# A change to a kernel

A Trainium2 kernel in Tile. Each change is traced through the code before it is run; then its result is given, and at the end why.

## The inputs

From the reference program:

~~~python
D_MODEL = 2048
BATCH = 1
SEQ = 256
DEPTH = 2
C_A = 512
H_B = 16
HEAD_DIM = 64
C_B = H_B * HEAD_DIM
C_C = 512
POOL_WINDOWS = (2, 4, 8, 16)
N_POOL_GROUPS = len(POOL_WINDOWS)
C_G = C_C // N_POOL_GROUPS
MIX_WIDTH = C_A + C_B + C_C
IN_WIDTH = 2 * C_A + 3 * C_B + C_C
CONV_WIDTH = 31
CONV_HALF = CONV_WIDTH // 2
DILATED_PATTERNS = ((128, 1), (512, 4), (2048, 16))
ATTN_BLOCK = 64
ROT_DIM = HEAD_DIM // 4
ROPE_THETA = 500000.0
FFN_HIDDEN = int(math.ceil((8 * D_MODEL / 3) / 256) * 256)
EPS = 1e-6
NEG = -1e30
kernel_name = "hybrid_conv_dilatedattn_pool_encoder"
_drawn_inputs = setup_inputs
def setup_inputs(seed: int = 0) -> dict:
    key = jax.random.key(seed)
    ks = jax.random.split(key, 20)
    f32 = jnp.float32
    def nrm(k, shape, scale):
        return jax.random.normal(k, shape, f32) * scale
    def gain(k, shape):
        return 1.0 + 0.05 * jax.random.normal(k, shape, f32)
    return {
        "x": jax.random.normal(ks[0], (BATCH, SEQ, D_MODEL), f32),
        "w_in": nrm(ks[1], (DEPTH, D_MODEL, IN_WIDTH), D_MODEL ** -0.5),
        "conv_w": nrm(ks[2], (DEPTH, CONV_WIDTH, C_A), CONV_WIDTH ** -0.5),
        "conv_b": nrm(ks[3], (DEPTH, C_A), 0.02),
        "conv_ln_g": gain(ks[4], (DEPTH, C_A)),
        "conv_ln_b": nrm(ks[5], (DEPTH, C_A), 0.02),
        "pool_w": nrm(ks[6], (DEPTH, N_POOL_GROUPS, C_G, C_G), C_G ** -0.5),
        "pool_scale": gain(ks[7], (DEPTH, C_C)),
        "g_mix": gain(ks[8], (DEPTH, MIX_WIDTH)),
        "w_out": nrm(ks[9], (DEPTH, MIX_WIDTH, D_MODEL), MIX_WIDTH ** -0.5),
        "g_pre_mix": gain(ks[10], (DEPTH, D_MODEL)),
        "g_post_mix": gain(ks[11], (DEPTH, D_MODEL)),
        "g_pre_ffn": gain(ks[12], (DEPTH, D_MODEL)),
        "g_post_ffn": gain(ks[13], (DEPTH, D_MODEL)),
        "w_gate": nrm(ks[14], (DEPTH, D_MODEL, FFN_HIDDEN), D_MODEL ** -0.5),
        "w_up": nrm(ks[15], (DEPTH, D_MODEL, FFN_HIDDEN), D_MODEL ** -0.5),
        "w_down": nrm(ks[16], (DEPTH, FFN_HIDDEN, D_MODEL), FFN_HIDDEN ** -0.5),
    }
def setup_inputs(seed=0):
    import zlib
    import numpy as np
    out = dict(_drawn_inputs(seed))
    spreads = {}
    factors = {'conv_ln_b': 4.083}
    for name, (base, spread) in spreads.items():
        noise = np.random.default_rng([zlib.crc32(name.encode()), seed]).standard_normal(out[name].shape)
        drawn = base * np.exp(spread * noise) if base else spread * noise
        out[name] = __import__('jax').numpy.asarray(drawn.astype(out[name].dtype))
    for name, factor in factors.items():
        out[name] = (out[name] * factor).astype(out[name].dtype)
    return out
~~~

## The kernel

This version passes the check below.

~~~python
from contextlib import ExitStack
import concourse.bass as bass
import concourse.tile as tile
from concourse import mybir
from concourse._compat import with_exitstack
F32 = mybir.dt.float32
F32R = mybir.dt.float32r
AF = mybir.ActivationFunctionType
ALU = mybir.AluOpType
AX = mybir.AxisListType
P = 128
S = 256
NT = S // P
D = 2048
KD = D // P
DEPTH = 2
C_A = 512
C_B = 1024
HALF_B = C_B // 2
HD = 64
ROT = 16
NHH = HALF_B // HD
FFN = 5632
CW = 31
CPAD = CW // 2
EPS = 1e-6
NB = 512
WIN_POOL = (2, 4, 8, 16)
LAG = 4
AHEAD = 3
RING = 8
RAW = 5
WARM = 3
@with_exitstack
def hybrid_encoder_kernel(
    ctx: ExitStack,
    tc: tile.TileContext,
    x, w_in, conv_w, conv_b, conv_ln_g, conv_ln_b, pool_w, pool_scale, g_mix,
    w_out, g_pre_mix, g_post_mix, g_pre_ffn, g_post_ffn, w_gate, w_up, w_down,
    c_ident, c_mask, c_rope, c_pool, out,
):
    nc = tc.nc
    ctx.enter_context(tc.manual_schedule())
    cst = ctx.enter_context(tc.tile_pool(name="cst", bufs=1))
    xp = ctx.enter_context(tc.tile_pool(name="xp", bufs=1))
    s4 = ctx.enter_context(tc.tile_pool(name="s4", bufs=22))
    s2 = ctx.enter_context(tc.tile_pool(name="s2", bufs=4))
    sm = ctx.enter_context(tc.tile_pool(name="sm", bufs=4))
    rawp = ctx.enter_context(tc.tile_pool(name="rawp", bufs=RAW))
    hlp = ctx.enter_context(tc.tile_pool(name="hlp", bufs=RING))
    acc0 = ctx.enter_context(tc.tile_pool(name="acc0", bufs=2, space=bass.MemoryType.PSUM))
    acc1 = ctx.enter_context(tc.tile_pool(name="acc1", bufs=2, space=bass.MemoryType.PSUM))
    trp = ctx.enter_context(tc.tile_pool(name="trp", bufs=2, space=bass.MemoryType.PSUM))
    scp = ctx.enter_context(tc.tile_pool(name="scp", bufs=1, space=bass.MemoryType.PSUM))
    pop = ctx.enter_context(tc.tile_pool(name="pop", bufs=1, space=bass.MemoryType.PSUM))
    accp = (acc0, acc1)
    class Job:
        def __init__(self, w, c0, kts, stat, done):
            self.w, self.c0, self.kts, self.stat, self.done = w, c0, kts, stat, done
            self.ps = [None, None]
    groups = []
    segments = []
    def add_jobs(jobs):
        for job in jobs:
            n = len(job.kts)
            for i in range(0, n, 2):
                groups.append((job, i))
    raw_t = {}
    hl_t = {}
    ptr = {"dma": 0, "prep": 0}
    def emit_dma(g):
        job, i = groups[g]
        k0 = job.kts[i][0]
        assert job.kts[i + 1][0] == k0 + 1
        t = rawp.tile([P, 2, NB], F32, tag="raw", name="raw")
        nc.sync.dma_start(
            t,
            job.w[k0 * P : (k0 + 2) * P, job.c0 : job.c0 + NB].rearrange(
                "(k p) n -> p k n", p=P
            ),
        )
        raw_t[g] = t
    def emit_prep(g):
        raw = raw_t.pop(g)
        hl = hlp.tile([P, 2, 2, NB], F32R, tag="hl", name="hl")
        if g == 0:
            nc.vector.tensor_copy(hl[:, 0], raw)
        else:
            nc.scalar.activation(hl[:, 0], raw, AF.Copy)
        nc.vector.tensor_tensor(hl[:, 1], raw, hl[:, 0].bitcast(F32), ALU.subtract)
        hl_t[g] = hl
    def pump(limit, tail):
        while ptr["prep"] < min(limit, len(groups)) and ptr["prep"] < tail + RING:
            while ptr["dma"] < min(ptr["prep"] + RAW, len(groups)):
                emit_dma(ptr["dma"])
                ptr["dma"] += 1
            emit_prep(ptr["prep"])
            ptr["prep"] += 1
    def emit_mm(g, t):
        job, i = groups[g]
        n = len(job.kts)
        if i == 0:
            job.ps[t] = accp[t].tile([P, NB], F32, tag=f"acc{t}", name=f"acc{t}")
        ps = job.ps[t]
        hl = hl_t[g]
        for j in range(2):
            xh, xl = job.stat(t, job.kts[i + j][1])
            first = i + j == 0
            last = i + j == n - 1
            nc.tensor.matmul(ps, xh, hl[:, 0, j], start=first, stop=False)
            nc.tensor.matmul(ps, xh, hl[:, 1, j], start=False, stop=False)
            nc.tensor.matmul(ps, xl, hl[:, 0, j], start=False, stop=last)
        if t == 1:
            hl_t.pop(g)
        if i + 2 >= n:
            job.ps[t] = None
            job.done(t, ps)
    tasks = []
    clock = {"step": 0}
    def spawn(gen, delay=0):
        tasks.append([clock["step"] + delay, gen])
    def run_tasks():
        i = 0
        while i < len(tasks):
            due, gen = tasks[i]
            if due <= clock["step"]:
                try:
                    w = next(gen)
                    tasks[i][0] = clock["step"] + (w or 1)
                except StopIteration:
                    tasks.pop(i)
                    continue
            i += 1
        clock["step"] += 1
    def rsqrt_mean(ss, n, cols, name):
        tot = ss
        if cols > 1:
            tot = sm.tile([P, 1], F32, tag="tot", name="tot")
            nc.vector.tensor_reduce(tot, ss, AX.X, ALU.add)
        ms = sm.tile([P, 1], F32, tag="ms", name="ms")
        nc.gpsimd.tensor_scalar(ms, tot, 1.0 / n, EPS, ALU.mult, ALU.add)
        rs = sm.tile([P, 1], F32, tag=name, name=name)
        nc.gpsimd.tensor_tensor(rs, ms, half_neg, ALU.pow)
        return rs
    def sumsq(dst, src):
        junk = s2.tile([P, NB], mybir.dt.bfloat16, tag="junk", name="junk", bufs=1)
        nc.scalar.activation(junk, src, AF.Square, accum_out=dst)
    def transpose4(srcs, dst, gcol):
        pst = trp.tile([P, 4, P], F32, tag="tr", name="tr")
        for j in range(4):
            nc.tensor.transpose(pst[:, j], srcs[j], ident)
        if gcol is None:
            nc.scalar.activation(dst[:, 0], pst, AF.Copy)
            nc.vector.tensor_tensor(dst[:, 1], pst, dst[:, 0].bitcast(F32), ALU.subtract)
        else:
            for j in range(4):
                g = gT[:, gcol + j : gcol + j + 1]
                nc.scalar.activation(dst[:, 0, j], pst[:, j], AF.Copy, scale=g)
            for j in range(4):
                g = gT[:, gcol + j : gcol + j + 1]
                nc.vector.scalar_tensor_tensor(
                    dst[:, 1, j], pst[:, j], g, dst[:, 0, j].bitcast(F32),
                    ALU.mult, ALU.subtract,
                )
    def blocks4(ap):
        return [ap[:, j * P : (j + 1) * P] for j in range(4)]
    def hl_tile(name):
        return s4.tile([P, 2, 4, P], F32R, tag="s4", name=name)
    def buf4(name, shape=(P, NT, NB)):
        return s4.tile(list(shape), F32, tag="s4", name=name)
    xT = {}
    yT = {}
    fT = {}
    rs_in = {}
    def stat_of(store):
        def stat(t, k):
            tl = store[t, k // 4]
            return tl[:, 0, k % 4], tl[:, 1, k % 4]
        return stat
    def xT_first(t, b):
        d = hl_tile("xT")
        transpose4(blocks4(xt[t, b]), d, 4 * b)
        xT[t, b] = d
    outs = {}
    oss = {}
    gpost = {}
    gpre = {}
    xg = {}
    def load_gain(src, l, dst):
        for h in range(2):
            g = s4.tile([P, 2, NB], F32, tag="s4", name="gain")
            nc.sync.dma_start(
                g, src[l, h * 1024 : (h + 1) * 1024].rearrange("(a n) -> a n", a=2)
                .partition_broadcast(P)
            )
            dst[h] = g
    def out_chunk_final(t, n):
        o = outs[n][:, t]
        if n == 0:
            oss[t] = sm.tile([P, 4], F32, tag=f"oss{t}", name="oss")
        sumsq(oss[t][:, n : n + 1], o)
        if n < 3:
            gain_chunk(t, n)
    def gain_chunk(t, n, eng=nc.gpsimd):
        o = outs[n][:, t]
        eng.tensor_tensor(o, o, gpost[n // 2][:, n % 2], ALU.mult)
    rs_post = {}
    def residual_scale(t):
        rs_post[t] = rsqrt_mean(oss[t], D, 4, f"rsp{t}")
    def x_update(t, n):
        nc.vector.scalar_tensor_tensor(
            xt[t, n], outs[n][:, t], rs_post[t], xt[t, n], ALU.mult, ALU.add
        )
    def x_gain(t, n, eng):
        g = s2.tile([P, NB], F32, tag="s2", name="xg")
        eng.tensor_tensor(g, xt[t, n], gpre[n // 2][:, n % 2], ALU.mult)
        xg[t, n] = g
    def x_store(t, n):
        nc.sync.dma_start(
            out[0, t * P : (t + 1) * P, n * NB : (n + 1) * NB], xt[t, n]
        )
    def xT_next(t, n):
        d = hl_tile("xT")
        transpose4(blocks4(xg.pop((t, n))), d, None)
        xT[t, n] = d
    ssx = {}
    def pre_sumsq(t, ns):
        if 0 in ns:
            ssx[t] = sm.tile([P, 4], F32, tag="ssx", name="ssx")
        for n in ns:
            sumsq(ssx[t][:, n : n + 1], xt[t, n])
    def pre_scale(t):
        ss = ssx[t]
        rs_in[t] = rsqrt_mean(ss, D, 4, f"rsin{t}")
    def mixer_jobs(l):
        st = {}
        bc = {}
        def load_layer():
            lnp = s4.tile([P, 2, NB], F32, tag="s4", name="lnp")
            nc.sync.dma_start(lnp[:, 0], conv_ln_g[l].partition_broadcast(P))
            nc.sync.dma_start(lnp[:, 1], conv_ln_b[l].partition_broadcast(P))
            pq = s4.tile([P, 2, NB], F32, tag="s4", name="pq")
            psc = pq[:, 0]
            nc.sync.dma_start(psc, pool_scale[l].partition_broadcast(P))
            pw = pq[:, 1].rearrange("p (g d) -> p g d", g=4)
            nc.sync.dma_start(pw, pool_w[l].rearrange("g c d -> c g d"))
            pm = []
            for t in range(NT):
                m = s4.tile([P, 4, S], F32, tag="s4", name="pm")
                nc.sync.dma_start(m, c_pool[:, t * P : (t + 1) * P].rearrange("g p s -> p g s"))
                pm.append(m)
            bc.update(lnp=lnp, psc=psc, pw=pw, pm=pm)
        def gate_done(t, ps):
            if t == 0:
                st["sig"] = buf4("sig")
            nc.scalar.activation(st["sig"][:, t], ps, AF.Sigmoid, scale=rs_in[t])
        def a_done(t, ps):
            if t == 0:
                st["h"] = buf4("h")
                st["hT"] = buf4("hT", (P, 4, S))
            nc.vector.scalar_tensor_tensor(
                st["h"][:, t], ps, rs_in[t], st["sig"][:, t], ALU.mult, ALU.mult
            )
            spawn(a_transpose(t), 2)
        def a_transpose(t):
            pst = trp.tile([P, 4, P], F32, tag="tr", name="tr")
            for j in range(4):
                nc.tensor.transpose(pst[:, j], st["h"][:, t, j * P : (j + 1) * P], ident)
            nc.scalar.activation(
                st["hT"][:, :, t * P : (t + 1) * P], pst, AF.Copy
            )
            if t == NT - 1:
                spawn(conv_task(), 1)
            return
            yield
        def conv_task():
            acc = buf4("cacc", (P, 4, S))
            n = 0
            for k in [CPAD] + [k for k in range(CW) if k != CPAD]:
                lo, hi = max(0, CPAD - k), min(S, S + CPAD - k)
                for c in range(4):
                    w = cwT[:, c, l * CW + k : l * CW + k + 1]
                    src = st["hT"][:, c, lo + k - CPAD : hi + k - CPAD]
                    if k == CPAD:
                        b = gT[:, G_CB + l * 4 + c : G_CB + l * 4 + c + 1]
                        nc.vector.tensor_scalar(acc[:, c], src, w, b, ALU.mult, ALU.add)
                    else:
                        nc.vector.scalar_tensor_tensor(
                            acc[:, c, lo:hi], src, w, acc[:, c, lo:hi], ALU.mult, ALU.add
                        )
                    n += 1
                    if n % 7 in (0, 3):
                        yield
            yA = buf4("yA")
            st["yA"] = yA
            for t in range(NT):
                yield 2
                pst = trp.tile([P, 4, P], F32, tag="tr", name="tr")
                for c in range(4):
                    nc.tensor.transpose(pst[:, c], acc[:, c, t * P : (t + 1) * P], ident)
                yield
                bs = sm.tile([P, 6], F32, tag="bs", name="bs")
                nc.vector.bn_stats(bs, pst.rearrange("p a b -> p (a b)"))
                mv = sm.tile([P, 2], F32, tag="mv", name="mv")
                nc.vector.bn_aggr(mv, bs)
                ve = sm.tile([P, 1], F32, tag="ve", name="ve")
                nc.gpsimd.tensor_scalar(ve, mv[:, 1:2], EPS, None, ALU.add)
                rstd = sm.tile([P, 1], F32, tag="rstd", name="rstd")
                nc.gpsimd.tensor_tensor(rstd, ve, half_neg, ALU.pow)
                yield
                y = yA[:, t]
                nc.vector.tensor_scalar(
                    y, pst.rearrange("p a b -> p (a b)"), mv[:, 0:1], rstd,
                    ALU.subtract, ALU.mult,
                )
                nc.gpsimd.tensor_tensor(y, y, bc["lnp"][:, 0], ALU.mult)
                nc.gpsimd.tensor_tensor(y, y, bc["lnp"][:, 1], ALU.add)
            yield 1
            for t in range(NT):
                nc.scalar.activation(yA[:, t], yA[:, t], AF.Silu)
            for t in range(NT):
                y = yA[:, t]
                ss = sm.tile([P, 1], F32, tag="ssA", name="ssA")
                sumsq(ss, y)
                rs = rsqrt_mean(ss, C_A, 1, "rsA")
                yield
                nc.scalar.activation(y, y, AF.Copy, scale=rs)
                yield
                d = hl_tile("yTA")
                transpose4(blocks4(y), d, G_MX + l * KD)
                yT[t, 0] = d
        def pool_done(t, ps):
            if t == 0:
                st["u"] = buf4("u")
            nc.scalar.activation(st["u"][:, t], ps, AF.Copy, scale=rs_in[t])
            if t == NT - 1:
                spawn(pool_task(), 2)
        def pool_task():
            pT = buf4("pT", (P, 4, S))
            for hf in range(2):
                pst = trp.tile([P, 2, S], F32, tag="tr", name="tr")
                for gi in range(2):
                    g = 2 * hf + gi
                    for t in range(NT):
                        nc.tensor.matmul(
                            pst[:, gi], st["u"][:, t, g * P : (g + 1) * P],
                            bc["pm"][t][:, g], start=t == 0, stop=t == NT - 1,
                        )
                nc.scalar.activation(pT[:, 2 * hf : 2 * hf + 2], pst, AF.Copy)
                yield
            yC = buf4("yC")
            yield
            for t in range(NT):
                pst = trp.tile([P, 4, P], F32, tag="tr", name="tr")
                for g in range(4):
                    nc.tensor.matmul(
                        pst[:, g], pT[:, g, t * P : (t + 1) * P], bc["pw"][:, g],
                        start=True, stop=True,
                    )
                y = yC[:, t]
                nc.vector.tensor_tensor(
                    y, pst.rearrange("p a b -> p (a b)"), bc["psc"], ALU.mult
                )
                ss = sm.tile([P, 1], F32, tag="ssC", name="ssC")
                sumsq(ss, y)
                rs = rsqrt_mean(ss, C_A, 1, "rsC")
                yield 2
                nc.scalar.activation(y, y, AF.Copy, scale=rs)
                yield
                d = hl_tile("yTC")
                transpose4(blocks4(y), d, G_MX + l * KD + 12)
                yT[t, 3] = d
        ysq = {}
        def qk_done(which, hf):
            def done(t, ps):
                if t == 0:
                    st[which, hf] = buf4(which)
                    st[which + "T", hf] = [
                        s4.tile([P, 4, S], F32R, tag="s4", name=which + "T") for _ in range(2)
                    ]
                z = st[which, hf][:, t]
                nc.scalar.activation(z, ps, AF.Copy, scale=rs_in[t])
                zr = z.rearrange("p (h e) -> p h e", e=HD)[:, :, :ROT]
                tab = sm.tile([P, 2, NHH, ROT], F32, tag="rtmp", name="rtmp", bufs=1)
                for c in range(2):
                    cb = rope[:, t, c].unsqueeze(1).to_broadcast([P, NHH, ROT])
                    nc.gpsimd.tensor_tensor(tab[:, c], zr, cb, ALU.mult)
                hr = ROT // 2
                nc.gpsimd.tensor_tensor(
                    zr[:, :, :hr], tab[:, 0, :, :hr], tab[:, 1, :, hr:], ALU.subtract
                )
                nc.gpsimd.tensor_tensor(
                    zr[:, :, hr:], tab[:, 0, :, hr:], tab[:, 1, :, :hr], ALU.add
                )
                spawn(qk_transpose(which, hf, t), 3)
            return done
        def qk_transpose(which, hf, t):
            pst = trp.tile([P, 4, P], F32, tag="tr", name="tr")
            for j in range(4):
                nc.tensor.transpose(
                    pst[:, j], st[which, hf][:, t, j * P : (j + 1) * P], ident
                )
            hi, lo = (a[:, :, t * P : (t + 1) * P] for a in st[which + "T", hf])
            nc.scalar.activation(hi, pst, AF.Copy)
            nc.vector.tensor_tensor(lo, pst, hi.bitcast(F32), ALU.subtract)
            return
            yield
        def v_done(hf):
            def done(t, ps):
                if t == 0:
                    st["v", hf] = buf4("v")
                nc.scalar.activation(st["v", hf][:, t], ps, AF.Copy, scale=rs_in[t])
            return done
        def head_task(hf, h):
            qT, kT, v = st["qT", hf], st["kT", hf], st["v", hf]
            pr, r0 = h // 2, (h % 2) * HD
            if h == 0:
                st["yB", hf] = buf4("yB")
            if h % 4 == 0:
                st["den", hf, h // 4] = sm.tile([P, NT, 4], F32, tag="den", name="den")
            den = st["den", hf, h // 4]
            sc = scp.tile([P, NT, S], F32, tag="sc", name="sc")
            pt = s2.tile([P, NT, S], F32, tag="s2", name="pt")
            mx = sm.tile([P, NT], F32, tag="mx", name="mx")
            for t in range(NT):
                for i, (a, b) in enumerate(((0, 0), (0, 1), (1, 0))):
                    nc.tensor.matmul(
                        sc[:, t], qT[a][r0 : r0 + HD, pr, t * P : (t + 1) * P],
                        kT[b][r0 : r0 + HD, pr], start=i == 0, stop=i == 2,
                    )
            for t in range(NT):
                nc.vector.tensor_tensor_reduce(
                    pt[:, t], sc[:, t], mask[:, t], 1.0, -3.0e38, ALU.add, ALU.max,
                    accum_out=mx[:, t : t + 1],
                )
            nmx = sm.tile([P, NT], F32, tag="nmx", name="nmx")
            nc.gpsimd.tensor_scalar(nmx, mx, -(HD ** -0.5), None, ALU.mult)
            yield
            for t in range(NT):
                nc.scalar.activation(
                    pt[:, t], pt[:, t], AF.Exp, bias=nmx[:, t : t + 1], scale=HD ** -0.5,
                    accum_out=den[:, t, h % 4 : h % 4 + 1],
                )
            yield
            pst = trp.tile([P, NT, S], F32, tag="tr", name="tr")
            for kt in range(NT):
                for t in range(NT):
                    nc.tensor.transpose(
                        pst[:, kt, t * P : (t + 1) * P], pt[:, t, kt * P : (kt + 1) * P], ident
                    )
            pT = s2.tile([P, NT, S], F32, tag="s2", name="pT")
            nc.scalar.activation(pT, pst, AF.Copy)
            yield 2
            if h % 4 == 0:
                st["po", hf] = pop.tile([P, NT, 4, HD], F32, tag="po", name="po")
            po = st["po", hf]
            for t in range(NT):
                for kt in range(NT):
                    nc.tensor.matmul(
                        po[:, t, h % 4], pT[:, kt, t * P : (t + 1) * P],
                        v[:, kt, h * HD : (h + 1) * HD], start=kt == 0, stop=kt == NT - 1,
                    )
            if h % 4 == 3:
                q4 = h // 4
                rden = sm.tile([P, NT, 4], F32, tag="rden", name="rden")
                nc.vector.reciprocal(rden, den)
                for t in range(NT):
                    nc.vector.tensor_tensor(
                        st["yB", hf][:, t, q4 * 256 : (q4 + 1) * 256].rearrange(
                            "p (h e) -> p h e", e=HD
                        ),
                        po[:, t],
                        rden[:, t].unsqueeze(2).to_broadcast([P, 4, HD]),
                        ALU.mult,
                    )
                if q4 == 1:
                    spawn(yB_task(hf), 2)
        def yB_task(hf):
            for t in range(NT):
                if hf == 0:
                    ysq[t] = sm.tile([P, 2], F32, tag=f"ysq{t}", name="ysq")
                y = st["yB", hf][:, t]
                sumsq(ysq[t][:, hf : hf + 1], y)
                d = hl_tile("yTB")
                transpose4(blocks4(y), d, G_MX + l * KD + 4 + 4 * hf)
                yT[t, 1 + hf] = d
                if hf == 1:
                    rs_b[t] = rsqrt_mean(ysq[t], C_B, 2, f"rsB{t}")
                yield
        rs_b = {}
        def attn_task(hf, pace):
            for h in range(NHH):
                spawn(head_task(hf, h))
                yield pace[h % len(pace)]
        def v_last(hf, pace):
            base = v_done(hf)
            def done(t, ps):
                base(t, ps)
                if t == NT - 1:
                    spawn(attn_task(hf, pace), 1)
            return done
        def k_last(hf, pace):
            base = qk_done("k", hf)
            def done(t, ps):
                base(t, ps)
                if t == NT - 1:
                    spawn(attn_task(hf, pace), 5)
            return done
        kin = [(k, k) for k in range(KD)]
        sx = stat_of(xT)
        q0, k0, v0, p0 = 1024, 2048, 3072, 4096
        wl = w_in[l]
        jobs = [
            Job(wl, C_A, kin, sx, gate_done),
            Job(wl, 0, kin, sx, a_done),
            Job(wl, p0, kin, sx, pool_done),
            Job(wl, q0, kin, sx, qk_done("q", 0)),
            Job(wl, k0, kin, sx, qk_done("k", 0)),
            Job(wl, v0, kin, sx, v_last(0, (2,))),
            Job(wl, q0 + HALF_B, kin, sx, qk_done("q", 1)),
            Job(wl, k0 + HALF_B, kin, sx, k_last(1, (1, 2))),
            Job(wl, v0 + HALF_B, kin, sx, v_done(1)),
        ]
        sy = stat_of(yT)
        def ac_done(n):
            def done(t, ps):
                if t == 0:
                    outs[n] = buf4("out")
                nc.scalar.activation(outs[n][:, t], ps, AF.Copy)
            return done
        def b_done(n):
            def done(t, ps):
                o = outs[n][:, t]
                nc.vector.scalar_tensor_tensor(o, ps, rs_b[t], o, ALU.mult, ALU.add)
                out_chunk_final(t, n)
            return done
        ac = [(k, k) for k in (12, 13, 14, 15, 0, 1, 2, 3)]
        bb = [(k, k) for k in range(4, 12)]
        for n in range(4):
            jobs.append(Job(w_out[l], n * NB, ac, sy, ac_done(n)))
        for n in range(4):
            jobs.append(Job(w_out[l], n * NB, bb, sy, b_done(n)))
        return jobs, load_layer
    def ffn_jobs(l):
        sx = stat_of(xT)
        kin = [(k, k) for k in range(KD)]
        sg = {}
        jobs = []
        parts = ((0, 1, 2, 3), (4, 5, 6, 7), (8, 9, 10))
        def gate_done(t, ps):
            sg[t] = s2.tile([P, NB], F32, tag="s2", name="sg")
            nc.scalar.activation(sg[t], ps, AF.Silu, scale=rs_in[t])
        def up_done(c):
            def done(t, ps):
                f = sg.pop(t)
                nc.vector.scalar_tensor_tensor(f, ps, rs_in[t], f, ALU.mult, ALU.mult)
                def tr():
                    d = hl_tile("fT")
                    transpose4(blocks4(f), d, None)
                    fT[t, c] = d
                    return
                    yield
                spawn(tr(), 1)
            return done
        def stat_f(c0):
            def stat(t, k):
                tl = fT[t, c0 + k // 4]
                return tl[:, 0, k % 4], tl[:, 1, k % 4]
            return stat
        def down_done(pi, n):
            def done(t, ps):
                if pi == 0 and t == 0:
                    outs[n] = buf4("out")
                o = outs[n][:, t]
                if pi == 0:
                    nc.scalar.activation(o, ps, AF.Copy)
                else:
                    nc.vector.tensor_tensor(o, ps, o, ALU.add)
                if pi == len(parts) - 1:
                    out_chunk_final(t, n)
            return done
        for pi, cs in enumerate(parts):
            for c in cs:
                jobs.append(Job(w_gate[l], c * NB, kin, sx, gate_done))
                jobs.append(Job(w_up[l], c * NB, kin, sx, up_done(c)))
            kts = [(cs[0] * 4 + k, k) for k in range(4 * len(cs))]
            for n in range(4):
                jobs.append(Job(w_down[l], n * NB, kts, stat_f(cs[0]), down_done(pi, n)))
        return jobs
    seg_info = []
    for l in range(DEPTH):
        jobs, load_layer = mixer_jobs(l)
        a = len(groups)
        add_jobs(jobs)
        seg_info.append(
            (a, len(groups), load_layer, (g_post_mix, l), (g_pre_ffn, l))
        )
        a = len(groups)
        add_jobs(ffn_jobs(l))
        nxt = (g_pre_mix, l + 1) if l + 1 < DEPTH else None
        seg_info.append((a, len(groups), None, (g_post_ffn, l), nxt))
    warm = s2.tile([P, NB], F32, tag="s2", name="warm")
    nc.vector.memset(warm, 0.0)
    tbl = cst.tile([P, 1], F32, name="tbl")
    nc.gpsimd.memset(tbl, 0.0)
    nc.scalar.activation(tbl, tbl, AF.Sigmoid)
    wps = scp.tile([P, NB], F32, tag="sc", name="wps")
    for i in range(WARM):
        nc.tensor.matmul(wps, warm[:, :P], warm, start=True, stop=True)
    half_neg = cst.tile([P, 1], F32, name="half_neg")
    nc.gpsimd.memset(half_neg, -0.5)
    xt = {}
    for t in range(NT):
        for n in range(4):
            xt[t, n] = xp.tile([P, NB], F32, tag=f"x{t}{n}", name=f"x{t}{n}")
    def load_x(t, n):
        nc.sync.dma_start(
            xt[t, n], x[0, t * P : (t + 1) * P, n * NB : (n + 1) * NB]
        )
    ident = cst.tile([P, P], F32, name="ident")
    g0row = s2.tile([P, P], F32, tag="s2", name="g0row")
    nc.sync.dma_start(ident, c_ident)
    nc.scalar.dma_start(g0row[:KD], g_pre_mix[0].rearrange("(k p) -> k p", p=P))
    for n in range(4):
        for t in range(NT):
            load_x(t, n)
            g = 2 * n + t
            if g < RAW:
                emit_dma(g)
    ptr["dma"] = RAW
    G_MX, G_CB, NG = KD, KD + DEPTH * KD, KD + DEPTH * KD + DEPTH * 4
    gT = cst.tile([P, NG], F32, name="gT")
    cwT = cst.tile([P, 4, DEPTH * CW], F32, name="cwT")
    mask = cst.tile([P, NT, S], F32, name="mask")
    rope = cst.tile([P, NT, 2, ROT], F32, name="rope")
    def setup_gains():
        pst = trp.tile([P, 4, P], F32, tag="tr", name="tr")
        nc.tensor.transpose(pst[:, 0, :KD], g0row[:KD], ident[:KD, :KD])
        nc.vector.tensor_copy(gT[:, :KD], pst[:, 0, :KD])
    rows = {}
    def load_setup():
        grow = s2.tile([P, P], F32, tag="s2", name="grow")
        cwrow = s2.tile([P, C_A], F32, tag="s2", name="cwrow")
        nc.sync.dma_start(grow[: DEPTH * KD], g_mix.rearrange("l (k p) -> (l k) p", p=P))
        nc.sync.dma_start(
            grow[DEPTH * KD : DEPTH * (KD + 4)], conv_b.rearrange("l (k p) -> (l k) p", p=P)
        )
        nc.sync.dma_start(cwrow[: DEPTH * CW], conv_w.rearrange("l k c -> (l k) c"))
        nc.sync.dma_start(rope, c_rope.rearrange("(t p) c r -> p t c r", p=P))
        nc.sync.dma_start(mask, c_mask.rearrange("(t p) k -> p t k", p=P))
        rows.update(grow=grow, cwrow=cwrow)
    def setup_rest():
        grow = rows["grow"]
        m = DEPTH * (KD + 4)
        pst = trp.tile([P, 4, P], F32, tag="tr", name="tr")
        nc.tensor.transpose(pst[:, 0, :m], grow[:m], ident[:m, :m])
        nc.vector.tensor_copy(gT[:, KD:NG], pst[:, 0, :m])
    def setup_conv():
        cwrow = rows["cwrow"]
        pst = trp.tile([P, 4, P], F32, tag="tr", name="tr")
        n = DEPTH * CW
        for c in range(4):
            nc.tensor.transpose(pst[:, c, :n], cwrow[:n, c * P : (c + 1) * P], ident[:n, :n])
        nc.vector.tensor_copy(cwT, pst[:, :, :n])
    setup_gains()
    for si, (g0, g1, load_layer, post, pre) in enumerate(seg_info):
        n = g1 - g0
        first_seg = si == 0
        last_seg = si == len(seg_info) - 1
        p1 = g0
        if first_seg:
            pump(g0 + 1, g0)
            xT_first(0, 0)
            xT_first(1, 0)
            pump(g0 + 2, g0)
        for s in range(n + LAG):
            t0 = g0 + s
            t1 = t0 - (1 if first_seg and s < 12 else LAG)
            if 7 <= s < n - 1:
                pump(t0 + 1 + AHEAD, p1)
            if s == n - 22:
                load_gain(*post, gpost)
                if pre is not None:
                    load_gain(*pre, gpre)
            if not last_seg and s == n + LAG - 1:
                xT_next(0, 0)
            if s < n:
                emit_mm(t0, 0)
            if s == n - 1:
                residual_scale(0)
            while p1 < g1 and p1 <= t1:
                emit_mm(p1, 1)
                p1 += 1
            if s == n - 1:
                if last_seg:
                    gain_chunk(0, 3, nc.vector)
                    for c in range(4):
                        x_update(0, c)
                        x_store(0, c)
                else:
                    gain_chunk(0, 3)
                    x_update(0, 0)
                    x_gain(0, 0, nc.vector)
                    x_update(0, 1)
                    x_gain(0, 1, nc.gpsimd)
                    x_update(0, 2)
                    x_gain(0, 2, nc.gpsimd)
                    pump(g1 + AHEAD, p1)
            if s == n + LAG - 1:
                if last_seg:
                    gain_chunk(1, 3, nc.vector)
                    residual_scale(1)
                    o = outs[2][:, 1]
                    nc.scalar.activation(o, o, AF.Copy, scale=rs_post[1])
                    nc.gpsimd.tensor_tensor(xt[1, 2], o, xt[1, 2], ALU.add)
                    for c in (0, 1, 3):
                        x_update(1, c)
                        x_store(1, c)
                    x_store(1, 2)
                else:
                    residual_scale(1)
                    x_update(0, 3)
                    gain_chunk(1, 3)
                    xT_next(0, 1)
            if first_seg:
                if s < 6:
                    xT_first(s % 2, s // 2 + 1)
                    pump(t0 + 3, p1)
                if s == 6:
                    pump(t0 + 4, p1)
                if s == 1:
                    load_setup()
                if s == 8:
                    setup_rest()
                if s == 10:
                    setup_conv()
                if s == 6:
                    pre_sumsq(0, range(4))
                    pre_scale(0)
                if s == 7:
                    pre_sumsq(1, range(4))
                    pre_scale(1)
            else:
                if s == 0:
                    x_update(1, 0)
                    x_gain(1, 0, nc.gpsimd)
                    x_gain(0, 3, nc.gpsimd)
                    pump(t0 + 4, p1)
                    xT_next(0, 2)
                if s == 1:
                    x_update(1, 1)
                    x_gain(1, 1, nc.gpsimd)
                    pump(t0 + 4, p1)
                if s == 2:
                    xT_next(1, 0)
                    x_update(1, 2)
                    x_gain(1, 2, nc.gpsimd)
                if s == 3:
                    xT_next(0, 3)
                    pump(t0 + 3, p1)
                    x_update(1, 3)
                    x_gain(1, 3, nc.gpsimd)
                if s in (4, 5, 6):
                    xT_next(1, s - 3)
                    pump(t0 + 3, p1)
                if s in (5, 6):
                    pre_sumsq(0, (2 * s - 10, 2 * s - 9))
                if s == 6:
                    pre_scale(0)
                if s in (8, 9):
                    pre_sumsq(1, (2 * s - 16, 2 * s - 15))
                if s == 9:
                    pre_scale(1)
            if load_layer is not None and s == 8:
                load_layer()
            run_tasks()
    assert not tasks
_INS = ["x", "w_in", "conv_w", "conv_b", "conv_ln_g", "conv_ln_b", "pool_w", "pool_scale",
        "g_mix", "w_out", "g_pre_mix", "g_post_mix", "g_pre_ffn", "g_post_ffn", "w_gate",
        "w_up", "w_down"]
_OUTS = [((1, 256, 2048), "float32")]
def _constants():
    import numpy as np
    ident = np.eye(P, dtype=np.float32)
    pos = np.arange(S)
    d = pos[None, :] - pos[:, None]
    cnt = (np.abs(d) <= 64).astype(np.int64) + (d % 4 == 0) + (d % 16 == 0)
    mask = np.where(cnt > 0, 8.0 * np.log(np.maximum(cnt, 1)), -1e30).astype(np.float32)
    half = ROT // 2
    inv = np.float32(500000.0) ** (-np.arange(0, ROT, 2, dtype=np.float32) / np.float32(ROT))
    ang = (pos.astype(np.float32)[:, None] * inv.astype(np.float32)[None, :]).astype(np.float32)
    rope = np.zeros((S, 2, ROT), np.float32)
    for i, f in enumerate((np.cos, np.sin)):
        rope[:, i, :half] = f(ang)
        rope[:, i, half:] = f(ang)
    pool = np.zeros((4, S, S), np.float32)
    for g, win in enumerate(WIN_POOL):
        for q in range(S):
            lo, hi = max(q - win // 2, 0), min(q + win - win // 2, S)
            pool[g, lo:hi, q] = 1.0 / (hi - lo)
            pool[g, q, q] -= 1.0
    return {"c_ident": ident, "c_mask": mask, "c_rope": rope, "c_pool": pool}
def kernel(**inputs):
    import numpy as _np
    import concourse.bacc as _bacc
    import concourse.tile as _tile
    from concourse import mybir as _mybir
    from concourse.bass_utils import run_bass_kernel_spmd as _run
    nc = _bacc.Bacc("TRN2", target_bir_lowering=False, num_devices=1)
    arrays, args = {}, []
    feeds = [(name, inputs[name]) for name in _INS] + list(_constants().items())
    for name, value in feeds:
        a = _np.ascontiguousarray(value)
        arrays[f"in_{name}_dram"] = a
        args.append(nc.dram_tensor(f"in_{name}_dram", a.shape, _mybir.dt.from_np(a.dtype), kind="ExternalInput").ap())
    for i, (shape, dtype) in enumerate(_OUTS):
        dt = _mybir.dt.from_np(_np.dtype(dtype))
        args.append(nc.dram_tensor(f"out_{i}_dram", shape, dt, kind="ExternalOutput").ap())
    with _tile.TileContext(nc) as tc:
        hybrid_encoder_kernel(tc, *args)
    r = _run(nc, [arrays], core_ids=[0])
    return r.results[0]["out_0_dram"]
~~~

## The check

Each version is built for the chip and then run in the instruction-level simulator with its race detector on. The run must end, and the outputs must be finite and agree with the reference within bounds. A version can fail by a data race, a semaphore race, a deadlock, NaN or inf, wrong values, a read of memory that it has not written, or a refusal by the build. The simulator fills memory that was never written with NaN and refuses most reads of bytes that still belong to an earlier tile. Tile gives a tile its slot at its first write; tiles of one tag take their slots in the order in which the code first writes them, while other ready work may be reordered; a deadlock over slots is found when the kernel is built. The race detector takes semaphore waits and drains, with what follows from them, as order. Queue order serves between TensorE's matmuls and transposes, except in the row-tile case below; on another engine it does not order a compute instruction's write after an earlier compute instruction's read, whatever the distance. It also counts as data races, when nothing orders them, two engines on one PSUM bank and 32-partition quadrant, reads included; two matmuls from different row tiles of one tiling mode into one bank and quadrant; and two Pool instructions in which different Q7 cores both read or both write the same 16 partitions, the cores being counted from each operand's start partition. A wait on an engine's compute instruction covers its earlier compute instructions. Most reads of SBUF or PSUM bytes last written under another tensor's name are refused, padding included.

## Change 1, to the kernel above

~~~diff
--- before.py
+++ after.py
@@ -28,7 +28,7 @@
 WIN_POOL = (2, 4, 8, 16)
 LAG = 4
 AHEAD = 3
-RING = 8
+RING = 7
 RAW = 5
 WARM = 3
 @with_exitstack
@@ -44,7 +44,7 @@
     cst = ctx.enter_context(tc.tile_pool(name="cst", bufs=1))
     xp = ctx.enter_context(tc.tile_pool(name="xp", bufs=1))
     s4 = ctx.enter_context(tc.tile_pool(name="s4", bufs=22))
-    s2 = ctx.enter_context(tc.tile_pool(name="s2", bufs=4))
+    s2 = ctx.enter_context(tc.tile_pool(name="s2", bufs=8))
     sm = ctx.enter_context(tc.tile_pool(name="sm", bufs=4))
     rawp = ctx.enter_context(tc.tile_pool(name="rawp", bufs=RAW))
     hlp = ctx.enter_context(tc.tile_pool(name="hlp", bufs=RING))
@@ -170,6 +170,7 @@
         return s4.tile(list(shape), F32, tag="s4", name=name)
     xT = {}
     yT = {}
+    yB = {}
     fT = {}
     rs_in = {}
     def stat_of(store):
@@ -370,7 +371,6 @@
                 d = hl_tile("yTC")
                 transpose4(blocks4(y), d, G_MX + l * KD + 12)
                 yT[t, 3] = d
-        ysq = {}
         def qk_done(which, hf):
             def done(t, ps):
                 if t == 0:
@@ -408,20 +408,22 @@
         def v_done(hf):
             def done(t, ps):
                 if t == 0:
-                    st["v", hf] = buf4("v")
-                nc.scalar.activation(st["v", hf][:, t], ps, AF.Copy, scale=rs_in[t])
+                    st["v", hf] = [
+                        s4.tile([P, NT, NB], F32R, tag="s4", name="v") for _ in range(2)
+                    ]
+                hi, lo = (a[:, t] for a in st["v", hf])
+                nc.scalar.activation(hi, ps, AF.Copy, scale=rs_in[t])
+                nc.vector.scalar_tensor_tensor(
+                    lo, ps, rs_in[t], hi.bitcast(F32), ALU.mult, ALU.subtract
+                )
             return done
         def head_task(hf, h):
             qT, kT, v = st["qT", hf], st["kT", hf], st["v", hf]
             pr, r0 = h // 2, (h % 2) * HD
-            if h == 0:
-                st["yB", hf] = buf4("yB")
-            if h % 4 == 0:
-                st["den", hf, h // 4] = sm.tile([P, NT, 4], F32, tag="den", name="den")
-            den = st["den", hf, h // 4]
             sc = scp.tile([P, NT, S], F32, tag="sc", name="sc")
             pt = s2.tile([P, NT, S], F32, tag="s2", name="pt")
             mx = sm.tile([P, NT], F32, tag="mx", name="mx")
+            den = sm.tile([P, NT], F32, tag="den", name="den")
             for t in range(NT):
                 for i, (a, b) in enumerate(((0, 0), (0, 1), (1, 0))):
                     nc.tensor.matmul(
@@ -439,8 +441,14 @@
             for t in range(NT):
                 nc.scalar.activation(
                     pt[:, t], pt[:, t], AF.Exp, bias=nmx[:, t : t + 1], scale=HD ** -0.5,
-                    accum_out=den[:, t, h % 4 : h % 4 + 1],
-                )
+                    accum_out=den[:, t : t + 1],
+                )
+            yield
+            rden = sm.tile([P, NT], F32, tag="rden", name="rden")
+            nc.vector.reciprocal(rden, den)
+            nc.gpsimd.tensor_tensor(
+                pt, pt, rden.unsqueeze(2).to_broadcast([P, NT, S]), ALU.mult
+            )
             yield
             pst = trp.tile([P, NT, S], F32, tag="tr", name="tr")
             for kt in range(NT):
@@ -448,45 +456,58 @@
                     nc.tensor.transpose(
                         pst[:, kt, t * P : (t + 1) * P], pt[:, t, kt * P : (kt + 1) * P], ident
                     )
-            pT = s2.tile([P, NT, S], F32, tag="s2", name="pT")
-            nc.scalar.activation(pT, pst, AF.Copy)
+            pT = [s2.tile([P, NT, S], F32R, tag="s2", name="pT") for _ in range(2)]
+            nc.scalar.activation(pT[0], pst, AF.Copy)
+            nc.vector.tensor_tensor(pT[1], pst, pT[0].bitcast(F32), ALU.subtract)
             yield 2
-            if h % 4 == 0:
-                st["po", hf] = pop.tile([P, NT, 4, HD], F32, tag="po", name="po")
+            if h % 2 == 0:
+                st["po", hf] = pop.tile([P, 2, S], F32, tag="po", name="po")
             po = st["po", hf]
-            for t in range(NT):
-                for kt in range(NT):
+            n = 0
+            for kt in range(NT):
+                for a, b in ((0, 0), (0, 1), (1, 0)):
                     nc.tensor.matmul(
-                        po[:, t, h % 4], pT[:, kt, t * P : (t + 1) * P],
-                        v[:, kt, h * HD : (h + 1) * HD], start=kt == 0, stop=kt == NT - 1,
+                        po[:, h % 2], v[a][:, kt, pr * P : (pr + 1) * P], pT[b][:, kt],
+                        start=n == 0, stop=n == 5,
                     )
-            if h % 4 == 3:
-                q4 = h // 4
-                rden = sm.tile([P, NT, 4], F32, tag="rden", name="rden")
-                nc.vector.reciprocal(rden, den)
+                    n += 1
+            if h % 2 == 0:
+                return
+            if pr == 0:
+                yB[hf] = [s4.tile([P, 4, S], F32R, tag="s4", name="yB") for _ in range(2)]
+            hi, lo = yB[hf]
+            col = G_MX + l * KD + 4 + 4 * hf + pr
+            sq = sqp[0] if (hf, pr) == (0, 0) else sqp[1]
+            rows = [slice(e * HD, (e + 1) * HD) for e in range(2)]
+            for e, r in enumerate(rows):
+                nc.scalar.activation(
+                    hi[r, pr], po[r, e], AF.Copy, scale=gT[r, col : col + 1]
+                )
+            for e, r in enumerate(rows):
+                nc.scalar.activation(sq[r], po[r, e], AF.Square)
+            for e, r in enumerate(rows):
+                nc.vector.scalar_tensor_tensor(
+                    lo[r, pr], po[r, e], gT[r, col : col + 1], hi[r, pr].bitcast(F32),
+                    ALU.mult, ALU.subtract,
+                )
+            if sq is sqp[1]:
+                nc.gpsimd.tensor_tensor(sqp[0], sqp[0], sq, ALU.add)
+            if hf == 1 and pr == 3:
+                yield 2
+                ssb = scp.tile([P, NT], F32, tag="sc", name="ssb")
                 for t in range(NT):
-                    nc.vector.tensor_tensor(
-                        st["yB", hf][:, t, q4 * 256 : (q4 + 1) * 256].rearrange(
-                            "p (h e) -> p h e", e=HD
-                        ),
-                        po[:, t],
-                        rden[:, t].unsqueeze(2).to_broadcast([P, 4, HD]),
-                        ALU.mult,
+                    nc.tensor.matmul(
+                        ssb[:, t : t + 1], sqp[0][:, t * P : (t + 1) * P], ones,
+                        start=True, stop=True,
                     )
-                if q4 == 1:
-                    spawn(yB_task(hf), 2)
-        def yB_task(hf):
-            for t in range(NT):
-                if hf == 0:
-                    ysq[t] = sm.tile([P, 2], F32, tag=f"ysq{t}", name="ysq")
-                y = st["yB", hf][:, t]
-                sumsq(ysq[t][:, hf : hf + 1], y)
-                d = hl_tile("yTB")
-                transpose4(blocks4(y), d, G_MX + l * KD + 4 + 4 * hf)
-                yT[t, 1 + hf] = d
-                if hf == 1:
-                    rs_b[t] = rsqrt_mean(ysq[t], C_B, 2, f"rsB{t}")
-                yield
+                ms = sm.tile([P, NT], F32, tag="msb", name="msb")
+                nc.vector.tensor_scalar(ms, ssb, 1.0 / C_B, EPS, ALU.mult, ALU.add)
+                rs = sm.tile([P, NT], F32, tag="rsb", name="rsb")
+                nc.gpsimd.tensor_tensor(
+                    rs, ms, half_neg.to_broadcast([P, NT]), ALU.pow
+                )
+                for t in range(NT):
+                    rs_b[t] = rs[:, t : t + 1]
         rs_b = {}
         def attn_task(hf, pace):
             for h in range(NHH):
@@ -521,7 +542,12 @@
             Job(wl, k0 + HALF_B, kin, sx, k_last(1, (1, 2))),
             Job(wl, v0 + HALF_B, kin, sx, v_done(1)),
         ]
-        sy = stat_of(yT)
+        def sy(t, k):
+            if 4 <= k < 12:
+                hi, lo = (a[:, k % 4, t * P : (t + 1) * P] for a in yB[k // 4 - 1])
+                return hi, lo
+            tl = yT[t, k // 4]
+            return tl[:, 0, k % 4], tl[:, 1, k % 4]
         def ac_done(n):
             def done(t, ps):
                 if t == 0:
@@ -609,6 +635,9 @@
         nc.tensor.matmul(wps, warm[:, :P], warm, start=True, stop=True)
     half_neg = cst.tile([P, 1], F32, name="half_neg")
     nc.gpsimd.memset(half_neg, -0.5)
+    ones = cst.tile([P, 1], F32, name="ones")
+    nc.gpsimd.memset(ones, 1.0)
+    sqp = [cst.tile([P, S], F32, name=f"sq{i}") for i in range(2)]
     xt = {}
     for t in range(NT):
         for n in range(4):
~~~

### Trace

1. The diff in order.
 - `RING` 8→7: slots of tag `hl` and the `pump` bound.
 - `s2` bufs 4→8, 2 KiB each.
 - New dict `yB`; `ysq` goes.
 - `v_done`: `v` becomes two F32R tiles of tag `s4`, written by ScalarE and VectorE.
 - `head_task`: `den` per head; a GpSimd multiply by 1/den with one more `yield`; `pT` as a pair in `s2`; `po` as `[P, 2, S]` per head pair.
 - Evacuation of `po` into two `s4` tiles `yB[hf]`; squares into `sqp`; `ssb` in tag `sc`; `rs_b` from it.
 - `yB_task` goes, with its transposes.
 - `sy` reads `yB` for k in 4..11.
 - `cst` gains `ones` and two `sq` tiles. `s4` stays at 22.

2. Space, in bytes per partition with 32-byte padding. cst 4096+32+2048 = 6176; xp 16384; s4 22·4096 = 90112; s2 16384 plus junk 1024; rawp 20480; hlp 7·8192 = 57344; sm 23 tags·128 + 1024 = 3968. The total is 211872 against about 208 KiB, as the Trainium skill's SBUF page gives for trn2. It fits by about 1,000. PSUM stays at 2+2+2+1+1 = 8 banks.

3. Does `RING = 7` starve a matmul? At a middle step `p1 = t0-4`, so prep stops below `t0+3`; group t0 is ready and t0+2 takes the slot of t0-5, already consumed. At s = n-1, `p1 = g1-4` and `pump(g1 + AHEAD, p1)` reaches g1+2. In the next segment s=1 reaches g0+4 and s=3 reaches g0+5, enough for s=4. Closed.

4. Arithmetic of the new attention. `po[:, h % 2]` is 128 value columns × 256 queries; rows `e*HD` of slice e are head e's. The odd head's `start` clears bits of the bank but not the even head's finished data, as the PSUM page states. Gains, squares and `hi`/`lo` use equal start partitions 0 and 64, with one PSUM input. `ones` sums 128 partitions, and `sqp[0]` was summed over 8 pairs: 1024 channels, matching `1.0 / C_B`. `sqp[0]` is first written whole by rows 0..63 and 64..127 at (0,0). Values hold.

5. Timing of reads. A head starts at s, exponentiates at s+1, normalises at s+2, transposes at s+3, does PV at s+5. For hf=1, `k_last` finishes at 67 and attention starts at 72; `st["v", 1]` exists from 71 and its t=1 half from 75, before PV at 77. The last pair is at 87 and `rs_b` at 89; the b jobs start at 88, read `yB[1]` from 90, and need `rs_b` at 91. Closed.

6. `s2` slots for hf=1: the first eight tiles are pt0, pt1, pT0 pair, pt2, pT1 pair, pt3. The ninth, at 78, needs pt0, read last at 75; pt4 at 78 needs pT0, read at 77. Closed for eight slots.

7. Tag `s4`, 22 slots. First the earlier code's count as a check of the method. Conv runs 124 operations with 35 yields from step 22, so `hT` is last read at 57. At 58 the old live set is xT 8, lnp 1, cacc 1, qT 2, kT 2, v 1, yTC 2, second q 1, second qT 2 = 20. `yA` at 61 makes 21, the old `yB` at 62 makes 22, `q` goes after 62, `k` at 63 makes 22 again, then `cacc` goes. The peak is exactly 22, which agrees with the constant.

8. The same count now. `v_done(0)` at 47 makes two tiles, so after step 58 there are 21: xT 8, lnp, cacc, qT 2, kT 2, v 2, yTC 2, q, qT 2. Head 1 starts at 54 and reaches PV at 59, where `yB[hf] = [s4.tile(...) ... for _ in range(2)]` is first written. `hi` takes slot 22. `lo`, written by `nc.vector.scalar_tensor_tensor`, would be tile 23.

9. Can any of the 22 be free by then? The xT tiles serve job 8 until at least 65; lnp is read at 65; cacc's second transposes come at 63; qT and kT of hf 0 serve head 7 at 66; v serves PV until 71; yTC serves the ac jobs from 72. The second `q` gets its t=1 half at 59 and is transposed through `spawn(qk_transpose(which, hf, t), 3)` at 62. The second qT and `hi` are read later still. So nothing is released before `lo` in code order; the earliest is `q` at 62.

10. Can step 62 run without `lo`? On TensorE, head 2's PV comes at 61 and first writes a new `po`; the pool `pop` has one slot, and the old `po` is read by `lo`'s own instruction. So `lo` waits for q's slot, q's transposes stand behind head 2's PV, and that PV waits for `lo`. On VectorE, the bn work at 60 and the `yA` write at 61 also stand behind `lo`; `yA` is moreover a later `s4` first write. With `tc.manual_schedule()` the written order is presumably kept. Reordering would have to lift the q transposes over head 2's PV to escape; the printed lines do not show whether that is allowed.

11. Remaining places. The `v` read operands are F32R pairs as in the scores. `rden` broadcast on GpSimd stays in SBUF. The POOL engine touches no PSUM; `ssb` is read by VectorE. `sqp` reuse in layer 1 is a tracked dependence on tiles. No further fault appears.

12. Weighing: space, values and timing hold, while `s4` needs 23 slots at step 59 and the cycle `lo` → q's slot → TensorE order → `po` → `lo` closes in written order. The forecast is a slot deadlock found at build; the chance left is that ready work is lifted over the blocked instructions.

Verdict before the run: it deadlocks (chance of passing: 12 in 100).

### Result

The version deadlocked.

~~~text
DeadlockException: Deadlock detected!
Tile raw_1805 (needed by I-1806, InstDMACopy from kernel.py::76) is waiting for a slot of tag 'raw' (without tag= or offset=, a tile's tag is its name) of pool 'rawp' (bufs=5); all of that tag's slots are held by raw_1592, raw_1630, raw_1668, raw_1709, raw_1762.
Tile yB_1744 (needed by I-1749, InstTensorScalarPtr from kernel.py::489) is waiting for a slot of tag 's4' of pool 's4' (bufs=22); all of that tag's slots are held by cacc_713, kT_1163, kT_1164, lnp_463, qT_1563, qT_1564, qT_911, qT_912, q_1562, v_1357, v_1358, xT_148, xT_162, xT_188, xT_220, xT_258, xT_289, xT_320, xT_351, yB_1743, yTC_1040, yTC_1130.
Tile po_1825 (needed by I-1826, InstMatmult from kernel.py::469) is waiting for a slot of tag 'po' (without tag= or offset=, a tile's tag is its name) of pool 'pop' (bufs=1); all of that tag's slots are held by po_1650.
If the tiles on a line above must be live at the same time, raise bufs= for their tag or give some of them another tag.
  line 848, in kernel: with _tile.TileContext(nc) as tc:
~~~

## Trying a fix

Steps 8 to 10 found it: `yB_1744` is `lo`, denied by 22 `s4` holders including `yB_1743` and `q_1562`; `po_1825` waits on `po_1650`. Conv's `yA` precedes q's release, so 24 slots are needed; one `hl` slot of 8192 bytes pays for two.

~~~diff
--- before.py
+++ after.py
@@ -29,5 +29,5 @@
 LAG = 4
 AHEAD = 3
-RING = 7
+RING = 6
 RAW = 5
 WARM = 3
@@ -44,5 +44,5 @@
     cst = ctx.enter_context(tc.tile_pool(name="cst", bufs=1))
     xp = ctx.enter_context(tc.tile_pool(name="xp", bufs=1))
-    s4 = ctx.enter_context(tc.tile_pool(name="s4", bufs=22))
+    s4 = ctx.enter_context(tc.tile_pool(name="s4", bufs=24))
     s2 = ctx.enter_context(tc.tile_pool(name="s2", bufs=8))
     sm = ctx.enter_context(tc.tile_pool(name="sm", bufs=4))
~~~

`yB` makes 23 at 59, `yA` 24 at 61, and `k` 24 at 63 after `q` leaves; the `kT` pair makes 23 at 66. Space stays 211872. With `RING` 6, middle prep reaches t0+1; at s = n-2 it reaches exactly g1-1, needed next without a pump, and the boundary reaches g1+1. The residual risk is a race or value fault that the deadlock hid. Chance of passing: 86 in 100.

The patched version passed the check.

The run confirms that 24 `s4` slots and six `hl` slots build and pass; no deadlock, race or value fault that the build stop had hidden appeared. The patched version was not run on a chip. The patch cures the fault and keeps the new attention whole. It gives up one more ring slot, so prepared weights may run one group less ahead. Neither line was tested alone, and the total of 211872 is a hand count.

## Why change 1 failed

The rule is the one in the check's text: a tile takes its slot at its first write, and tiles of one tag take theirs in the order of the code. A release that stands behind the waiting write, in one engine's order or through another engine's wait, can never free that slot. Before the change, `v` and `yB` were one tile each, `yB` was first written three steps later, and the count peaked at exactly the pool's size.

The raw line is likely a consequence: VectorE stands at the blocked write, so the weight split behind it cannot release its raw tiles.

On a chip. The build stops while the instructions are being ordered, so no program exists and nothing reaches a chip.

The trace in hindsight. Steps 8 to 10 decided it and hold. The space total in step 2 and the step numbers in 3, 5, 6 and 7 recount the same. Step 10 rested on a guess, "presumably kept", and left open whether the q transposes could be lifted over head 2's PV; the deadlock shows that no such escape was found. The wait of the raw tile was not foreseen. The space that step 2 left, about 1,000 bytes, is less than one `s4` slot, so the patched version takes its bytes from the weight ring. Step 11's finding of no further fault agrees with the pass.

To carry over. When a change adds long-lived tiles to a tag, writes them earlier or reads them later, count the tag's live tiles at each first write that this touches, then ask whether the next release stands behind the instruction that waits, in one engine's order or, as here through `po`, by way of another engine's wait. Carry the count on past the first shortage before choosing how many slots to add.
